# Reworked final RMSNorm tail: per-token statistics in columns, and the output scaling shared among the Vector, Scalar and GpSimd engines

A Trainium2 kernel in raw Bass, reviewed for correctness before it was run.

## The reference

~~~python
import jax, jax.numpy as jnp
from jax import lax
import numpy as np
D_MODEL = 2048
BATCH = 1
SEQ = 512
DEPTH = 1
D_PLE = 256
RMS_EPS = 1e-6
POOL_WINDOWS = (2, 4, 8, 16)
N_POOL_GROUPS = 4
POOL_GROUP_DIM = 128
D_POOL = N_POOL_GROUPS * POOL_GROUP_DIM
N_HEADS = 12
QK_NOPE_DIM = 128
QK_ROPE_DIM = 64
QK_HEAD_DIM = QK_NOPE_DIM + QK_ROPE_DIM
V_HEAD_DIM = 128
Q_LORA_RANK = 512
KV_LORA_RANK = 512
D_ATTN = N_HEADS * V_HEAD_DIM
ROPE_THETA = 10000.0
Q_BLOCK = 128
D_MIX = D_POOL + D_ATTN
D_IN = D_POOL + Q_LORA_RANK + KV_LORA_RANK + QK_ROPE_DIM
PEER_HEADS = 8
PEER_N_KEYS = 128
PEER_N_EXPERTS = PEER_N_KEYS * PEER_N_KEYS
PEER_TOPK = 16
PEER_HALF_DIM = 128
PEER_QUERY_DIM = 2 * PEER_HALF_DIM
PEER_TOKEN_CHUNK = 128
PEER_V_SCALE = 0.5
kernel_name = "hymba_pool_mla_peer_block"
def rmsnorm(x, g):
    xf = x.astype(jnp.float32)
    y = xf * lax.rsqrt(jnp.mean(xf * xf, axis=-1, keepdims=True) + RMS_EPS)
    return (y * g.astype(jnp.float32)).astype(x.dtype)
def rope_tables(positions):
    inv_freq = ROPE_THETA ** (-jnp.arange(0, QK_ROPE_DIM, 2, dtype=jnp.float32) / QK_ROPE_DIM)
    ang = positions.astype(jnp.float32)[..., None] * inv_freq
    return jnp.cos(ang), jnp.sin(ang)
def apply_rope(x, cos, sin):
    half = x.shape[-1] // 2
    x1, x2 = x[..., :half], x[..., half:]
    c = cos.astype(x.dtype)
    s = sin.astype(x.dtype)
    return jnp.concatenate([x1 * c - x2 * s, x2 * c + x1 * s], axis=-1)
def pool_mixer(xp, pool_w, pool_scale):
    b, s, _ = xp.shape
    xg = xp.astype(jnp.float32).reshape(b, s, N_POOL_GROUPS, POOL_GROUP_DIM)
    csum = jnp.cumsum(xg, axis=1)
    t = jnp.arange(s)
    outs = []
    for gi, w in enumerate(POOL_WINDOWS):
        c = csum[:, :, gi]
        lag = jnp.pad(c[:, :s - w], ((0, 0), (w, 0), (0, 0)))
        cnt = jnp.minimum(t + 1, w).astype(jnp.float32)[None, :, None]
        outs.append((c - lag) / cnt - xg[:, :, gi])
    pooled = jnp.stack(outs, axis=2).astype(xp.dtype)
    mixed = jnp.einsum('bsgc,gcd->bsgd', pooled, pool_w).reshape(b, s, D_POOL)
    return mixed * pool_scale
def mla_attention(q_c, kv_c, k_r, q_norm_g, w_uq, kv_norm_g, w_ukv, cos, sin):
    b, s, _ = q_c.shape
    q = (rmsnorm(q_c, q_norm_g) @ w_uq).reshape(b, s, N_HEADS, QK_HEAD_DIM)
    q_nope = q[..., :QK_NOPE_DIM]
    q_rope = apply_rope(q[..., QK_NOPE_DIM:], cos[:, :, None], sin[:, :, None])
    kv = (rmsnorm(kv_c, kv_norm_g) @ w_ukv).reshape(b, s, N_HEADS, QK_NOPE_DIM + V_HEAD_DIM)
    k_nope = kv[..., :QK_NOPE_DIM]
    v = kv[..., QK_NOPE_DIM:]
    k_rope = apply_rope(k_r, cos, sin)
    scale = QK_HEAD_DIM ** -0.5
    outs = []
    for qb in range(s // Q_BLOCK):
        q0 = qb * Q_BLOCK
        kend = q0 + Q_BLOCK
        sc = (jnp.einsum('bqhd,bkhd->bhqk', q_nope[:, q0:kend], k_nope[:, :kend])
              + jnp.einsum('bqhr,bkr->bhqk', q_rope[:, q0:kend], k_rope[:, :kend]))
        sc = sc.astype(jnp.float32) * scale
        causal = jnp.arange(kend)[None, :] <= (q0 + jnp.arange(Q_BLOCK))[:, None]
        sc = jnp.where(causal, sc, jnp.float32(-1e30))
        pr = jax.nn.softmax(sc, axis=-1).astype(v.dtype)
        outs.append(jnp.einsum('bhqk,bkhd->bqhd', pr, v[:, :kend]))
    o = jnp.concatenate(outs, axis=1)
    return o.reshape(b, s, D_ATTN)
def peer_ffn(xn, wq, sub_keys, u, v):
    b, s, d = xn.shape
    t = b * s
    xt = xn.reshape(t, d)
    q = (xt @ wq).reshape(t, PEER_HEADS, 2, PEER_HALF_DIM)
    sc = jnp.einsum('thpc,hpnc->thpn', q, sub_keys).astype(jnp.float32)
    top_v, top_i = lax.top_k(sc, PEER_TOPK)
    kk = PEER_TOPK * PEER_TOPK
    cand_v = (top_v[:, :, 0, :, None] + top_v[:, :, 1, None, :]).reshape(t, PEER_HEADS, kk)
    cand_id = (top_i[:, :, 0, :, None] * PEER_N_KEYS + top_i[:, :, 1, None, :]).reshape(t, PEER_HEADS, kk)
    best_v, best_pos = lax.top_k(cand_v, PEER_TOPK)
    expert = jnp.take_along_axis(cand_id, best_pos, axis=-1)
    gate = jax.nn.softmax(best_v, axis=-1).astype(xn.dtype)
    n_chunks = t // PEER_TOKEN_CHUNK
    def chunk_fn(args):
        xc, ec, gc = args
        hc = jnp.einsum('cd,chkd->chk', xc, u[ec])
        ac = gc * jax.nn.gelu(hc)
        return jnp.einsum('chk,chkd->cd', ac, v[ec])
    out = lax.map(chunk_fn, (
        xt.reshape(n_chunks, PEER_TOKEN_CHUNK, d),
        expert.reshape(n_chunks, PEER_TOKEN_CHUNK, PEER_HEADS, PEER_TOPK),
        gate.reshape(n_chunks, PEER_TOKEN_CHUNK, PEER_HEADS, PEER_TOPK)))
    return out.reshape(b, s, d)
def setup_inputs(seed: int = 0) -> dict:
    key = jax.random.key(seed)
    ks = jax.random.split(key, 24)
    f32 = jnp.float32
    nrm = lambda k, shape, sc: jax.random.normal(k, shape, f32) * sc
    gain = lambda k, shape: 1.0 + 0.02 * jax.random.normal(k, shape, f32)
    L = DEPTH
    return {
        "x": jax.random.normal(ks[0], (BATCH, SEQ, D_MODEL), f32),
        "p": jax.random.normal(ks[1], (DEPTH, BATCH, SEQ, D_PLE), f32),
        "positions": jnp.broadcast_to(jnp.arange(SEQ, dtype=jnp.int32), (BATCH, SEQ)),
        "mix_norm_g": gain(ks[2], (L, D_MODEL)),
        "w_in": nrm(ks[3], (L, D_MODEL, D_IN), D_MODEL ** -0.5),
        "pool_w": nrm(ks[4], (L, N_POOL_GROUPS, POOL_GROUP_DIM, POOL_GROUP_DIM), POOL_GROUP_DIM ** -0.5),
        "pool_scale": gain(ks[5], (L, D_POOL)),
        "q_norm_g": gain(ks[6], (L, Q_LORA_RANK)),
        "w_uq": nrm(ks[7], (L, Q_LORA_RANK, N_HEADS * QK_HEAD_DIM), Q_LORA_RANK ** -0.5),
        "kv_norm_g": gain(ks[8], (L, KV_LORA_RANK)),
        "w_ukv": nrm(ks[9], (L, KV_LORA_RANK, N_HEADS * (QK_NOPE_DIM + V_HEAD_DIM)), KV_LORA_RANK ** -0.5),
        "w_o": nrm(ks[10], (L, D_MIX, D_MODEL), D_MIX ** -0.5),
        "ffn_norm_g": gain(ks[11], (L, D_MODEL)),
        "peer_wq": nrm(ks[12], (L, D_MODEL, PEER_HEADS * PEER_QUERY_DIM), D_MODEL ** -0.5),
        "peer_sub_keys": nrm(ks[13], (L, PEER_HEADS, 2, PEER_N_KEYS, PEER_HALF_DIM), PEER_HALF_DIM ** -0.5),
        "peer_u": nrm(ks[14], (L, PEER_N_EXPERTS, D_MODEL), D_MODEL ** -0.5),
        "peer_v": nrm(ks[15], (L, PEER_N_EXPERTS, D_MODEL), PEER_V_SCALE),
        "ple_norm_g": gain(ks[16], (L, D_MODEL)),
        "ple_w_gate": nrm(ks[17], (L, D_MODEL, D_MODEL), D_MODEL ** -0.5),
        "ple_w_proj": nrm(ks[18], (L, D_PLE, D_MODEL), D_PLE ** -0.5),
        "final_norm_g": gain(ks[19], (D_MODEL,)),
    }
def reference(x, p, positions, mix_norm_g, w_in, pool_w, pool_scale, q_norm_g, w_uq,
              kv_norm_g, w_ukv, w_o, ffn_norm_g, peer_wq, peer_sub_keys, peer_u, peer_v,
              ple_norm_g, ple_w_gate, ple_w_proj, final_norm_g):
    cos, sin = rope_tables(positions)
    h = x
    o1 = D_POOL
    o2 = o1 + Q_LORA_RANK
    o3 = o2 + KV_LORA_RANK
    for i in range(DEPTH):
        z = rmsnorm(h, mix_norm_g[i]) @ w_in[i]
        y_pool = pool_mixer(z[..., :o1], pool_w[i], pool_scale[i])
        y_attn = mla_attention(z[..., o1:o2], z[..., o2:o3], z[..., o3:],
                               q_norm_g[i], w_uq[i], kv_norm_g[i], w_ukv[i], cos, sin)
        h = h + jnp.concatenate([y_pool, y_attn], axis=-1) @ w_o[i]
        h = h + peer_ffn(rmsnorm(h, ffn_norm_g[i]), peer_wq[i], peer_sub_keys[i], peer_u[i], peer_v[i])
        gate = jax.nn.sigmoid(rmsnorm(h, ple_norm_g[i]) @ ple_w_gate[i])
        h = h + gate * (p[i] @ ple_w_proj[i])
    return rmsnorm(h, final_norm_g)
_drawn_inputs = setup_inputs
def setup_inputs(seed=0):
    import zlib
    import numpy as np
    out = dict(_drawn_inputs(seed))
    spreads = {}
    factors = {'pool_scale': 18.488,
     'q_norm_g': 5.738,
     'kv_norm_g': 4.477,
     'ple_norm_g': 64.0,
     'final_norm_g': 8.472,
     'ffn_norm_g': 5.907}
    for name, (base, spread) in spreads.items():
        noise = np.random.default_rng([zlib.crc32(name.encode()), seed]).standard_normal(out[name].shape)
        drawn = base * np.exp(spread * noise) if base else spread * noise
        out[name] = __import__('jax').numpy.asarray(drawn.astype(out[name].dtype))
    for name, factor in factors.items():
        out[name] = (out[name] * factor).astype(out[name].dtype)
    return out
~~~

## The kernel before

This version passed the check below.

Parts that the change does not touch are left out, as marked.

~~~python
from contextlib import ExitStack
import concourse.bass as bass
import numpy as np
from concourse import mybir
F32 = mybir.dt.float32
F32R = mybir.dt.float32r
BF16 = mybir.dt.bfloat16
U32 = mybir.dt.uint32
I32 = mybir.dt.int32
ALU = mybir.AluOpType
ACT = mybir.ActivationFunctionType
AX = mybir.AxisListType
P = 128
T = 512
D = 2048
DC = D // P
TC = T // P
EPS = 1e-6
HEADS = 12
LC = 512 // P
QK = 192
SCALE = QK ** -0.5
WINDOWS = (2, 4, 8, 16)
PH = 8
TOPK = 16
NK = 128
HK = PH * TOPK
TD = 352
TCD = TD // P + 1
TK = 32
D_PLE = 256
U_IN = 0
N_IN = 13
U_HEAD0 = U_IN + N_IN
HEAD_HALF = 6
U_V = U_HEAD0 + 1
N_V = HEADS // 4
U_HEAD = U_V + N_V - 1
U_WO = U_HEAD + HEADS
U_WQ = U_WO + DC
GROUP = 4
N_GROUPS = NK // GROUP
U_ALONE = U_WQ + 2 * PH + 2 * (PH - 1)
ALONE = 12
U_BLOCK = U_ALONE + ALONE
PAIRS = 4
PLAIN = ALONE - PAIRS
U_PEER = U_WQ + 2 * PH + N_GROUPS
PER_GROUP = 7
N_PEER = PER_GROUP * N_GROUPS
U_PROJ = U_PEER + N_PEER
U_AHEAD = U_PEER + 1 + PER_GROUP
N_AHEAD = U_PROJ - U_AHEAD
U_GATE = U_PROJ + 2
C_IDENT, C_IOTA, C_MASK, C_DUP = 0, 128, 256, 384
C_GAIN = 512
G_MIX, G_FFN, G_PLE, G_FIN, G_Q, G_KV, G_POOL = (C_GAIN + o for o in (0, 16, 32, 48, 64, 68, 72))
N_GAIN = 76
TB = 32
N_TB = TD // TB
PUT_TB = P // TB
ONE_TB = N_TB - PUT_TB
OH = 8
N_OH = ONE_TB * TB // OH
RUN = 4
ROWS = HK
EARLY = 16
PER_G = 10
ROWS_B = TK
ALL_ROWS = ROWS + ROWS_B
G_DOT = (ALL_ROWS - EARLY) // PER_G
def build_block(nc, x_t, p_t, positions, gains, consts, rope_cols, pool_inv, w_in, pool_w, w_head, w_v,
                w_o, w_q, keys, u_t, u_rows, v, w_proj, w_gate, out_t):
    ctx = ExitStack()
    with ctx:
        base = (nc.sbuf_base + 63) // 64 * 64
        h_dram = nc.dram_tensor("spilled_scores", (N_GROUPS, P, TD), F32, kind="Internal").ap()
        g_dram = nc.dram_tensor("gate_matrix", (N_TB, P, NK, TB), F32, kind="Internal").ap()
        def at(name, offset, shape, dtype=F32):
            return nc.alloc_sbuf_tensor_at(name, shape, dtype, offset=base + offset)
        K = 1024
# ... lines 82 to 174 left out
        H = TD * 4
        a_hi = [at(f"a_hi{i}", one + H * i, [P, TD], F32R) for i in range(5)]
        a_lo = [at(f"a_lo{i}", one + H * (5 + i), [P, TD], F32R) for i in range(5)]
        g_tile = [at(f"g_tile{i}", one + 10 * H + 4 * H * i, [P, N_TB, GROUP, TB]) for i in range(2)]
        h_s = at("h_s", one + 18 * H, [P, TD])
        h_g = at("h_g", one + 19 * H, [P, TD])
        h_a = at("h_a", one + 20 * H, [P, TD])
        h_pre = [at(f"h_pre{i}", one + (21 + i) * H, [P, TD]) for i in range(2)]
        row_acc = x_rows
        x_rows_b = at("x_rows_b", one + 32 * K - 256, [P, D])
        row_acc_b = x_rows_b
        stage_b = [at("stage_b0", rest + 5 * K, [P, 4, P]), at("stage_b1", one + 60 * K, [P, 4, P])]
        raw_b = [at(f"raw_b{s}", one + (56 + 4 * s) * K - 256, [P, 8, P]) for s in range(2)]
        row = [at(f"row{i}", o, [P, D]) for i, o in enumerate((8 * K, 24 * K, one + 40 * K - 256, one + 48 * K - 256))]
        pt = at("pt", one + 40 * K - 256, [P, 2, T])
        pt_hi = at("pt_hi", one + 44 * K - 256, [P, 2, T], F32R)
        pt_lo = at("pt_lo", one + 48 * K - 256, [P, 2, T], F32R)
        sq_h = [at(f"sq_h{i}", one + (52 + 2 * i) * K - 256, [P, T]) for i in range(2)]
        proj = at("proj", one, [P, DC, T])
        g_pre = at("g_pre", one + 56 * K, [P, T])
        g_sig = at("g_sig", one + 58 * K, [P, T])
        g_mul = at("g_mul", one + 60 * K, [P, T])
        bank = [ctx.enter_context(nc.psum_tensor(f"bank{i}", [P, T], F32)) for i in range(8)]
        def sem(name):
            return ctx.enter_context(nc.semaphore(name))
        raw_loaded = [sem(f"raw_loaded{s}") for s in range(2)]
        raw_ahead = [[sem(f"raw_ahead{x}{s}") for s in range(2)] for x in range(2)]
        hi_ready = sem("hi_ready")
        lo_ready = sem("lo_ready")
        weights_used = sem("weights_used")
        const_in = sem("const_in")
        small_in = sem("small_in")
        x_in = [sem(f"x_in{i}") for i in range(4)]
        consts_done = sem("consts_done")
        x1_hi_ready = sem("x1_hi_ready")
        x1_ready = sem("x1_ready")
        sq_ready = sem("sq_ready")
        x_added = sem("x_added")
# ... lines 213 to 272 left out
        e_scaled, e_gelu, e_gated, e_hi, e_ready = (
            sem(f"e_{n}") for n in ("scaled", "gelu", "gated", "hi", "ready"))
        v_done = sem("v_done")
        v_added = sem("v_added")
        fold_made, expert_b_in = sem("fold_made"), sem("expert_b_in")
        stage_ready, stage_used = sem("stage_ready"), sem("stage_used")
        stage_b_ready, stage_b_used = sem("stage_b_ready"), sem("stage_b_used")
        rows_out, col_made = sem("rows_out"), sem("col_made")
        row_in = [sem(f"row_in{i}") for i in range(4)]
        row_done = sem("row_done")
        dots_gelu, mix_ready = sem("dots_gelu"), sem("mix_ready")
        acc_turned, acc_added = sem("acc_turned"), sem("acc_added")
        p_in = sem("p_in")
        p_hi, p_ready = sem("p_hi"), sem("p_ready")
        x3_hi_ready, x3_ready, h3_sq = (sem(f"x3_{n}") for n in ("hi", "ready", "sq"))
        proj_done, act_proj_out, dve_proj_out = sem("proj_done"), sem("act_proj_out"), sem("dve_proj_out")
        gate_pre, gate_sig, gate_mul, h_end = (sem(f"gate_{n}") for n in ("pre", "sig", "mul", "end"))
        end_sq = sem("end_sq")
        fin_ready = sem("fin_ready")
        out_stored = sem("out_stored")
        PER_TOPK = 22
        ROPE_STEPS = 11
        ACC = DC + 1
        def a_slot(m, par):
            return m if m or not par else GROUP
        def head_block(j):
            return j if j < HEAD_HALF else j - HEAD_HALF + 8
        def chunk(tensor, n):
            if isinstance(n, int):
                return tensor[:, n, :]
            return tensor[:, bass.ds(n, 1), :].rearrange("p a t -> p (a t)")
        def row_loads(k):
            return k // 2 + 1 if k < EARLY else (k - EARLY) // 4 + 1 + (EARLY // 2 if k % 4 < 2 else 0)
        def a_places(g):
            return (0, 1, 2, 3, 4, 5, 6, 8) if g < 2 else (0, 1, 2, 3, 4, 6, 7, 9)
        def b_places(g):
            return (7, 9, 10, 11) if g < 2 else (5, 8)
# ... lines 310 to 320 left out
        U_SPARE, U_HOME = U_ALONE + 2, peer_unit(N_GROUPS - 1, 0)
        def place(u, slot, rows=False):
            if slot == 0 and (U_SPARE <= u < U_HOME if isinstance(u, int) else rows):
                return 2
# ... lines 325 to 329 left out
        def _(sp):
            def load_unit(u, halves, parts=(0, 1)):
                for s in parts:
# ... lines 333 to 335 left out
                    sp.dma_start(dst, src).then_inc(raw_loaded[s], 16)
            def load_peer(g, k, par, halves, first=False):
                if first:
                    return load_unit(peer_unit(g, k), halves(raw))
# ... lines 340 to 346 left out
            def v_part(g, quarter, raw=raw):
                vr = v.rearrange("(g m e) (q c) -> g q e m c", g=N_GROUPS, m=GROUP, q=4)
                return lambda s: (raw[s][:, :, :].rearrange("p (m c) e -> p m (c e)", m=2),
                                  vr[g, quarter, :, 2 * s:2 * s + 2, :])
            sp.dma_start(gain[:, :], gains).then_inc(small_in, 16)
            for i in range(4):
                if i < 2:
                    load_unit(0, packed(w_in, 0), parts=(i,))
                sp.dma_start(h[:, 4 * i:4 * i + 4, :], x_t[:, 4 * i:4 * i + 4, :]).then_inc(x_in[i], 16)
            sp.dma_start(ident[:, :], consts[:, C_IDENT:C_IDENT + P]).then_inc(const_in, 16)
            sp.dma_start(iota[:, :], consts[:, C_IOTA:C_IOTA + P]).then_inc(const_in, 16)
            sp.dma_start(mask_f[:, :], consts[:, C_MASK:C_MASK + P]).then_inc(const_in, 16)
# ... lines 359 to 361 left out
            sp.dma_start(pool_wt[:, :, :], pool_w).then_inc(const_in, 16)
            sp.dma_start(pos_i[:, :], positions.to_broadcast([P, T])).then_inc(const_in, 16)
            with sp.Fori(1, N_IN) as n:
                load_unit(n, packed(w_in, n))
# ... lines 366 to 414 left out
            def load_g(g, par):
# ... lines 416 to 418 left out
                sp.dma_start(h_pre[par][:, :], h_dram[g]).then_inc(h_in[par], 16)
            def peer_group(g, par, first=False, last=False):
                if not first:
                    for m in range(1, GROUP - 1):
# ... lines 423 to 430 left out
                for q in range(4):
                    load_peer(g, 3 + q - (1 if last else 0), par, lambda b: v_part(g, q, b), first=first)
            load_g(0, 0)
            peer_group(0, 0, first=True)
            sp.wait_ge(g_stored[0], 16 * ((ONE_TB + 1) // 2))
            sp.wait_ge(stage_b_used, 4)
            peer_group(1, 1)
            with sp.Fori(1, N_GROUPS // 2 - 1) as g2:
                peer_group(2 * g2, 0)
                peer_group(2 * g2 + 1, 1)
            peer_group(N_GROUPS - 2, 0)
            sp.wait_ge(row_done, 2 * ALL_ROWS)
            sp.dma_start(pt[:, :, :], p_t).then_inc(p_in, 16)
            peer_group(N_GROUPS - 1, 1, last=True)
            for n in range(2):
                load_unit(U_PROJ + n, packed(w_proj, n))
            with sp.Fori(0, DC) as n:
                load_unit(n + U_GATE, packed(w_gate, n))
            for i in range(DC // 2):
                sp.wait_ge(fin_ready, 2 * i + 2)
                sp.dma_start(out_t[:, 2 * i:2 * i + 2, :], proj[:, 2 * i:2 * i + 2, :]).then_inc(out_stored, 16)
            sp.wait_ge(out_stored, 16 * (DC // 2))
        @block.tensor
        def _(pe):
            def passes(out, blk, slot, m_hi, m_lo, first, last):
                pe.matmul(out, w_hi[slot][:, blk, :], m_hi, start=first, stop=False)
                pe.matmul(out, w_hi[slot][:, blk, :], m_lo, start=False, stop=False)
                return pe.matmul(out, w_lo[slot][:, blk, :], m_hi, start=False, stop=last)
            def half_in(u, s):
                pe.wait_ge(lo_ready, 2 * u + 1 + s)
            def unit(u, slot, out, x_hi, x_lo, before=None, quarter_done=None):
                for b in range(16):
                    if b % 8 == 0:
                        half_in(u, b // 8)
                    if before:
                        before(b)
                    mm = passes(out, b, slot, x_hi(b), x_lo(b), b == 0, b == 15)
                    if b == 15:
                        mm.then_inc(weights_used, 1)
                    if quarter_done and b % 4 == 3:
                        quarter_done(b // 4)
            def all_x1(tensor):
                return lambda b: tensor[:, b, :]
            def dense_x2(tensor):
                return lambda b: tensor[:, b, 0:TD]
            def unit_x1(u, slot, k, **more):
                unit(u, slot, bank[k][:, :], all_x1(x1_hi), all_x1(x1_lo), **more)
            def unit_x2(u, slot, k, **more):
                unit(u, slot, bank[k][:, :], all_x1(x2_hi), all_x1(x2_lo), **more)
            def unit_dense(u, slot, k, **more):
                unit(u, place(u, slot, rows=True), bank[k][:, 0:TD], dense_x2(x2_hi), dense_x2(x2_lo), **more)
            def in_unit(u, slot):
# ... lines 483 to 487 left out
            def x_sum(quarter):
                if quarter == 1:
                    pe.wait_ge(x_added, 2)
                    pe.matmul(bank[7][:, :], ones[:, :], x_acc[0][:, :], start=True, stop=False)
                    pe.matmul(bank[7][:, :], ones[:, :], x_acc[1][:, :], start=False, stop=True).then_inc(stat_sum, 1)
            unit_x1(0, 0, 0, before=lambda b: pe.wait_ge(x1_ready, b + 1))
            unit_x1(1, 1, 1)
# ... lines 495 to 498 left out
            def latent_sum(i):
                pe.wait_ge(lat_sq, i + 1)
                pe.wait_ge(stat_var, i + 1)
                for c in range(LC):
                    mm = pe.matmul(bank[7][:, :], ones[:, :], sq_l[:, c, :], start=(c == 0), stop=(c == LC - 1))
                mm.then_inc(stat_sum, 1)
            latent_sum(0)
            with pe.Fori(0, 2) as i:
# ... lines 507 to 514 left out
            def project(part, u, slot, out, lat):
                for c in range(LC):
# ... lines 517 to 519 left out
                    mm = passes(out[:, :], blk, slot, l_hi[lat][:, c, :], l_lo[lat][:, c, :], c == 0, c == LC - 1)
                mm.then_inc((q_done, r_done, weights_used)[part], 1)
            def scores(hd):
                pe.wait_ge(act_proj, 2 * hd + 2)
# ... lines 524 to 532 left out
            def turn_probs(hd, t):
# ... lines 534 to 539 left out
                for c in range(t + 1):
                    mm = pe.transpose(out[:, c * P:(c + 1) * P], prob[:, t * (t + 1) // 2 + c, :], ident[:, :])
                mm.then_inc(turned, 1)
            def mix_head(hd, par):
                pe.wait_ge(dve_turned, 2 * hd + 2)
# ... lines 545 to 693 left out
            def g_group(q, s, first=False):
                pe.wait_ge(oh_g, q + 1)
                for half in range(2):
# ... lines 697 to 699 left out
                    for t in range(4):
                        o = 4 * half + t
                        for part in range(3):
                            mm = pe.matmul(out[:, t * P:(t + 1) * P],
                                           one_ij[s][:, OH + o, :, :].rearrange("p a r -> p (a r)"),
                                           one_g[s][:, OH * part + o, :, :].rearrange("p a r -> p (a r)"),
                                           start=part == 0, stop=part == 2)
                    mm.then_inc(g_done, 1)
            def g_pair(b):
                for j in range(2):
# ... lines 710 to 720 left out
            def turn_acc(i):
                if i >= 2:
                    pe.wait_ge(acc_added, i - 1)
                for j in range(4):
                    c = 4 * i + j
                    mm = pe.transpose(bank[6 + i % 2][:, j * P:(j + 1) * P], row_acc[:, c * P:(c + 1) * P], ident[:, :])
                mm.then_inc(acc_turned, 1)
            def fold_acc_b():
                pe.wait_ge(acc_added, 3)
                for c in range(DC):
                    mm = pe.matmul(bank[6][:, c * TK:(c + 1) * TK], row_acc_b[:, c * P:(c + 1) * P], fold[:, :],
                                   start=True, stop=True)
                mm.then_inc(acc_turned, 1)
            for b in range(PAIRS):
                g_pair(b)
# ... lines 736 to 738 left out
            def first_product(u, slot, b, scaled):
                if scaled is not None:
                    pe.wait_ge(e_scaled, scaled)
                unit_dense(u, slot, b)
            def second_product(g, par, q, u, slot, first=False):
                if q == 0:
                    pe.wait_ge(e_ready, GROUP * g + GROUP)
                half_in(u, 0)
                half_in(u, 1)
                for c in range(4):
                    if not (first and q == 0):
                        pe.wait_ge(v_added, 16 * g + 4 * q - 3 + c)
                    for m in range(GROUP):
                        a = a_slot(m, par)
                        mm = passes(bank[2 + c][:, 0:TD], 4 * m + c, slot, a_hi[a][:, :], a_lo[a][:, :],
                                    m == 0, m == GROUP - 1)
                    mm.then_inc(v_done if c < 3 else weights_used, 1)
            def peer_group(g, par, first=False, last=False, turn=False):
                for k, scaled in enumerate((g * GROUP, g * GROUP + 1, g * GROUP + 3)[:2 if last else 3]):
                    first_product(peer_unit(g, k), peer_slot(k, par), (1 + k + par) % 2,
# ... lines 759 to 780 left out
            for n in range(DC):
# ... lines 782 to 784 left out
                if n >= 4:
                    pe.wait_ge(dve_proj_out if n % 2 else act_proj_out, n // 2 - 1)
                elif n >= 2:
                    pe.wait_ge(v_added, 16 * N_GROUPS - 5 + n)
                for c in range(2):
                    mm = passes(bank[n % 4][:, :], b + c, u % 2, pt_hi[:, c, :], pt_lo[:, c, :], c == 0, c == 1)
                mm.then_inc(weights_used if n % 8 == 7 else proj_done, 1)
            pe.wait_ge(x3_ready, DC)
            pe.wait_ge(act_proj_out, DC // 2)
            pe.wait_ge(dve_proj_out, DC // 2)
            unit_x2(U_GATE, U_GATE % 2, 0)
            pe.wait_ge(acc_step, 2 * ACC)
            pe.matmul(bank[7][:, :], ones[:, :], acc[:, :], start=True, stop=True).then_inc(stat_sum, 1)
            unit_x2(U_GATE + 1, (U_GATE + 1) % 2, 1)
            with pe.Fori(1, DC // 2) as i:
                for k in range(2):
                    pe.wait_ge(gate_pre, 2 * i + k - 1)
                    unit_x2(2 * i + k + U_GATE, (U_GATE + k) % 2, k)
            pe.wait_ge(acc_step, 3 * ACC)
            pe.matmul(bank[7][:, :], ones[:, :], acc[:, :], start=True, stop=True).then_inc(stat_sum, 1)
        @block.scalar
        def _(act):
            def hi(u, slot, halves=(0, 1), n=8, ahead=0):
                slot = place(u, slot)
                for s in halves:
                    act.wait_ge(raw_loaded[s], 16 * u + (16 - 16 * ahead))
                    if s == 0 and not (isinstance(u, int) and u < 2):
                        act.wait_ge(weights_used, u - 1)
                    act.activation(w_hi[slot][:, 8 * s:8 * s + n, :], raw[s][:, 0:n, :], ACT.Copy)\
                       .then_inc(hi_ready, 1)
            def hi_peer(g, k, par, halves=(0, 1), first=False):
                u, slot = peer_unit(g, k), peer_slot(k, par)
                if first:
                    return hi(u, slot, halves)
                slot = place(u, slot, rows=True)
                if isinstance(u, int) and U_HOME <= u < U_HOME + 2:
                    act.wait_ge(row_done, 2 * ALL_ROWS)
                x = ahead_buffer(k, par)
                for s in halves:
                    act.wait_ge(raw_ahead[x][s], ahead_loaded(g, k, par))
                    if s == 0:
                        act.wait_ge(weights_used, u - 1)
                    act.activation(w_hi[slot][:, 8 * s:8 * s + 8, :], raw_two[x][s][:, :, :], ACT.Copy).then_inc(hi_ready, 1)
            def alone():
                act.wait_ge(small_in, 16)
            def std(k, buf):
                act.wait_ge(stat_var, k + 1)
                act.activation(buf[:, :], buf[:, :], ACT.Sqrt).then_inc(stat_std, 1)
# ... lines 833 to 841 left out
            for c in range(DC):
                if c == 12:
                    hi(2, 0)
                act.activation(sq_x[:, c, :], h[:, c, :], ACT.Square).then_inc(sq_ready, 1)
            hi(3, 1)
            std(0, rinv)
# ... lines 848 to 851 left out
            def latent_sq(i):
                act.wait_ge(in_out, 4 * i + 4)
                act.activation(sq_l[:, :, :], z[:, 4 * i:4 * i + 4, :], ACT.Square).then_inc(lat_sq, 1)
            def latent_hi(i):
                for c in range(LC):
                    act.wait_ge(lat_norm, 4 * i + c + 1)
                    act.activation(l_hi[i][:, c, :], z[:, 4 * i + c, :], ACT.Copy).then_inc(lat_hi, 1)
            hi(6, 0)
            latent_sq(0)
# ... lines 861 to 870 left out
            act.wait_ge(key_sum, 1)
            act.activation(key_r[:, :], bank[6][:, :], ACT.Copy).then_inc(key_ready, 1)
            hi(U_HEAD0, U_HEAD0 % 2, n=HEAD_HALF)
            def head_q(hd):
                act.wait_ge(q_done, hd + 1)
                act.activation(q_n[:, :], bank[0][:, :], ACT.Copy, scale=SCALE).then_inc(act_proj, 1)
            def head_k(u):
                act.wait_ge(weights_used, u + 1)
                act.activation(k_n[:, :], bank[0][:, :], ACT.Copy).then_inc(act_proj, 1)
            def head_turned(hd, t):
                act.wait_ge(turned, 4 * hd + t + 1)
# ... lines 882 to 884 left out
            def head_mixed(hd, y):
                alone()
                act.wait_ge(mixed, hd + 1)
                act.activation(y, bank[6][:, :], ACT.Copy).then_inc(y_hi, 1)
            def head_exp(hd):
                for t in range(TC):
# ... lines 891 to 1074 left out
            def rows_evict_b(i):
                act.wait_ge(stage_b_used, i + 1)
                if i == 0:
                    act.wait_ge(g_stored[0], 16 * ((ONE_TB + 1) // 2))
                    act.wait_ge(g_stored[1], 16 * (ONE_TB // 2))
                act.activation(x_rows_b[:, 4 * P * i:4 * P * (i + 1)], bank[6 + i % 2][:, :], ACT.Copy).then_inc(rows_out, 1)
            def gelu(j):
                act.wait_ge(e_scaled, j + 1)
                act.activation(h_g[:, :], h_s[:, :], ACT.Gelu_apprx_tanh).then_inc(e_gelu, 1)
            def gated_hi(j, a):
                act.wait_ge(e_gated, j + 1)
                act.activation(a_hi[a][:, :], h_a[:, :], ACT.Copy).then_inc(e_hi, 1)
            def activate(j, a):
                gelu(j)
                gated_hi(j, a)
            def third_hi(c):
                act.wait_ge(v_added, 16 * (N_GROUPS - 1) + c + 1)
                act.wait_ge(acc_added, 5)
                act.activation(x2_hi[:, c, :], h[:, c, :], ACT.Copy,
                               scale=gain[:, G_PLE - C_GAIN + c:G_PLE - C_GAIN + c + 1]).then_inc(x3_hi_ready, 1)
                if c >= 2:
                    act.wait_ge(acc_step, ACC + c)
                act.activation(sq_h[c % 2][:, :], h[:, c, :], ACT.Square).then_inc(h3_sq, 1)
            def peer_group(g, par, first=False, last=False):
                p = g * GROUP + 1
                def between(k, j, a):
# ... lines 1101 to 1147 left out
            act.wait_ge(row_done, ALL_ROWS)
            act.activation(mix[:, :], dots[:, :], ACT.Gelu_apprx_tanh, scale=rinv_col[:, 0:1]).then_inc(dots_gelu, 1)
            act.activation(mix_b[:, :], dots_b[:, :], ACT.Gelu_apprx_tanh, scale=rinv_col[:, 2:3]).then_inc(dots_gelu, 1)
            with act.Fori(G_DOT // 2, N_GROUPS // 2 - 1) as g2:
                peer_group(2 * g2, 0)
# ... lines 1153 to 1155 left out
            for c in range(2):
                act.activation(pt_hi[:, c, :], pt[:, c, :], ACT.Copy).then_inc(p_hi, 1)
            peer_group(N_GROUPS - 1, 1, last=True)
            hi(U_PROJ + 1, (U_PROJ + 1) % 2, ahead=N_AHEAD)
            for n in range(0, DC, 2):
                if n == 8:
                    hi(U_GATE, U_GATE % 2, ahead=N_AHEAD)
                act.wait_ge(proj_done, n + 1 - n // 8)
                act.activation(proj[:, n, :], bank[n % 4][:, :], ACT.Copy).then_inc(act_proj_out, 1)
            hi(U_GATE + 1, (U_GATE + 1) % 2, ahead=N_AHEAD)
            std(4, rinv)
            def gate_out(n, k, more=True):
                if more:
                    hi(n + U_GATE + 1, (U_GATE + 1 + k) % 2, ahead=N_AHEAD)
                act.wait_ge(gate_pre, n + 1)
                act.activation(g_sig[:, :], g_pre[:, :], ACT.Sigmoid).then_inc(gate_sig, 1)
                alone()
                act.wait_ge(h_end, n + 1)
                act.activation(bank[2 + k][:, :], chunk(h, n), ACT.Square).then_inc(end_sq, 1)
            act.wait_ge(gate_pre, 1)
            act.activation(g_sig[:, :], g_pre[:, :], ACT.Sigmoid).then_inc(gate_sig, 1)
            act.wait_ge(h_end, 1)
            act.activation(bank[2][:, :], h[:, 0, :], ACT.Square).then_inc(end_sq, 1)
            with act.Fori(0, (DC - 2) // 2) as i:
                gate_out(2 * i + 1, 1)
                gate_out(2 * i + 2, 0)
            gate_out(DC - 1, 1, more=False)
            std(5, rinv)
        @block.vector
        def _(dve):
            def lo(u, slot, halves=(0, 1), n=8):
                slot = place(u, slot)
                for s in halves:
                    dve.wait_ge(hi_ready, 2 * u + s + 1)
                    dve.tensor_tensor(w_lo[slot][:, 8 * s:8 * s + n, :], raw[s][:, 0:n, :],
                                      w_hi[slot][:, 8 * s:8 * s + n, :].bitcast(F32), ALU.subtract)\
                       .then_inc(lo_ready, 1)
            def lo_peer(g, k, par, halves=(0, 1), first=False):
                u, slot = peer_unit(g, k), peer_slot(k, par)
                if first:
                    return lo(u, slot, halves)
                slot = place(u, slot, rows=True)
                x = ahead_buffer(k, par)
                for s in halves:
                    dve.wait_ge(hi_ready, 2 * u + s + 1)
                    dve.tensor_tensor(w_lo[slot][:, 8 * s:8 * s + 8, :], raw_two[x][s][:, :, :],
                                      w_hi[slot][:, 8 * s:8 * s + 8, :].bitcast(F32), ALU.subtract).then_inc(lo_ready, 1)
            def inverse(k, buf, n):
                dve.wait_ge(stat_sum, k + 1)
                dve.tensor_scalar(buf[:, :], bank[7][:, :], 1.0 / n, EPS, ALU.mult, ALU.add).then_inc(stat_var, 1)
                dve.wait_ge(stat_std, k + 1)
                dve.reciprocal(buf[:, :], buf[:, :]).then_inc(stat_inv, 1)
                dve.wait_ge(stat_inv, k + 1)
            dve.memset(ones[:, :], 1.0).then_inc(consts_done, 1)
            for c in range(DC):
                if c % 4 == 0 and c < 8:
# ... lines 1212 to 1216 left out
            dve.wait_ge(const_in, 16 * 8)
            dve.tensor_copy(ident_b[:, :], ident[:, :]).then_inc(consts_done, 1)
            dve.tensor_copy(mask_b[:, :], mask_f[:, :]).then_inc(consts_done, 1)
            dve.tensor_copy(ident_r[:, :], ident[:, :]).then_inc(consts_done, 1)
            dve.tensor_reduce(fold[:, :], ident[:, :].rearrange("p (q t) -> p t q", t=TK), AX.X, ALU.add)\
               .then_inc(fold_made, 1)
# ... lines 1223 to 1226 left out
            def in_evict(u, slot):
                dve.wait_ge(weights_used, u + 1)
                dve.tensor_tensor(chunk(z, u), bank[slot][:, :], rinv[:, :], ALU.mult).then_inc(in_out, 1)
            add_squares(0)
            lo(2, 0)
# ... lines 1232 to 1385 left out
            LOWEST = -3.0e38
# ... lines 1387 to 1728 left out
            for n in range(1, DC, 2):
                if n == 9:
                    lo(U_GATE, U_GATE % 2)
                if n % 8 == 7:
                    dve.wait_ge(weights_used, U_PROJ + n // 8 + 1)
                else:
                    dve.wait_ge(proj_done, n + 1 - n // 8)
                dve.tensor_copy(proj[:, n, :], bank[n % 4][:, :]).then_inc(dve_proj_out, 1)
            lo(U_GATE + 1, (U_GATE + 1) % 2)
            inverse(4, rinv, D)
            acc_clear()
            def gate_out(n, k, more=True):
                if more:
                    lo(n + U_GATE + 1, (U_GATE + 1 + k) % 2)
                dve.wait_ge(weights_used, n + U_GATE + 1)
                dve.tensor_tensor(g_pre[:, :], bank[k][:, :], rinv[:, :], ALU.mult).then_inc(gate_pre, 1)
                dve.wait_ge(gate_sig, n + 1)
                dve.tensor_tensor(g_mul[:, :], g_sig[:, :], chunk(proj, n), ALU.mult).then_inc(gate_mul, 1)
                dve.wait_ge(gate_mul, n + 1)
                dve.tensor_tensor(chunk(h, n), chunk(h, n), g_mul[:, :], ALU.add).then_inc(h_end, 1)
                acc_add(2, n, 2 + k, end_sq)
            gate_out(0, 0, more=False)
            with dve.Fori(0, (DC - 2) // 2) as i:
                gate_out(2 * i + 1, 1)
                gate_out(2 * i + 2, 0)
            gate_out(DC - 1, 1, more=False)
            inverse(5, rinv, D)
            for c in range(DC):
                dve.scalar_tensor_tensor(proj[:, c, :], h[:, c, :],
                                         gain[:, G_FIN - C_GAIN + c:G_FIN - C_GAIN + c + 1], rinv[:, :],
                                         ALU.mult, ALU.mult).then_inc(fin_ready, 1)
        @block.gpsimd
        def _(pool):
            pool.memset(zeros[:, :], 0.0).then_inc(zeros_made, 1)
            steps = [0]
            def win_do(ins):
                steps[0] += 1
                ins.then_inc(win_step, 1)
                pool.wait_ge(win_step, steps[0])
            for g, w in enumerate(WINDOWS):
                if g:
                    pool.wait_ge(pooled, g)
                pool.wait_ge(in_out, 10 + g)
                src, i = z[:, 9 + g, :], 0
                for e in range(g + 1):
                    s = 2 ** e
                    win_do(pool.tensor_tensor(win[i][:, s:T], src[:, s:T], src[:, 0:T - s], ALU.add))
                    win_do(pool.tensor_copy(win[i][:, 0:s], src[:, 0:s]))
                    src, i = win[i][:, :], 1 - i
                win_do(pool.tensor_scalar(win[i][:, w:T], src[:, w:T], 1.0 / w, None, ALU.mult))
                win_do(pool.tensor_tensor(win[i][:, 0:w], src[:, 0:w], p_inv[:, g, 0:w], ALU.mult))
                pool.tensor_tensor(z[:, 9 + g, :], win[i][:, :], z[:, 9 + g, :], ALU.subtract).then_inc(pooled, 1)
            def copy_v(hd, k):
                pool.tensor_copy(v_h[k][:, :, :].rearrange("p c d -> p (c d)"), chunk(v_all, hd + 4))\
                    .then_inc(v_copied, 1)
            pool.wait_ge(v_out, 4 * N_V)
            copy_v(0, 0)
            copy_v(1, 1)
            with pool.Fori(1, HEADS // 2) as i:
                for k in range(2):
                    pool.wait_ge(mixed, 2 * i + k - 1)
                    copy_v(2 * i + k, k)
            def put_gate_of(hd, k):
                if k == 0:
                    pool.wait_ge(topk_step, PER_TOPK * (hd + 1))
                    if hd:
                        pool.wait_ge(gates_put, 16 * TOPK * hd)
                pool.indirect_dma_start(g_dram.rearrange("b j i t -> (b j i t)").unsqueeze(1),
                                        bass.IndirectOffsetOnAxis(ap=cell[:, hd, k:k + 1], axis=0),
                                        put_gate[:, hd, k:k + 1], None, compute_op=ALU.add)\
                    .then_inc(gates_put, 16)
            def load_row(n, index=None, table=None):
                b = n % 2 if n < EARLY else n % 4
                if n < EARLY + 2:
# ... lines 1803 to 1807 left out
                if before >= 0:
                    pool.wait_ge(row_done, before + 1)
                if index is None:
                    index, table = expert[:, n // TOPK, n % TOPK:n % TOPK + 1], u_rows
                pool.indirect_dma_start(row[b][:, :], None, table, bass.IndirectOffsetOnAxis(ap=index, axis=0))\
                    .then_inc(row_in[b], 16)
            def load_group(g, a_from, b_from, table, start=0):
                for n in range(start, 12 if g < 2 else 10):
# ... lines 1816 to 1821 left out
                    load_row(first_place(g) + n, index, table)
            pool.wait_ge(zeros_stored, 16 * 2 * PUT_TB)
            for hd in range(PH - 1):
                for k in range(TOPK):
                    put_gate_of(hd, k)
                    if hd == PH - 2 and k == TOPK // 2:
                        pool.wait_ge(rows_out, 4)
                        pool.wait_ge(weights_used, U_SPARE)
                        load_row(0)
                        load_row(1)
            for k in range(2, EARLY + 2):
                if k < EARLY:
                    put_gate_of(PH - 1, k - 2)
                load_row(k)
            for k in range(EARLY - 2, TOPK):
                put_gate_of(PH - 1, k)
            for s in range(2):
                pool.wait_ge(g_stored[s], 16 * ((ONE_TB + 1 - s) // 2))
            pool.wait_ge(expert_b_in, 16 * 8)
            pool.wait_ge(g_in[0], 16)
            for g in range(G_DOT):
                load_group(g, EARLY + 8 * g, 4 * g if g < 2 else 4 + 2 * g, u_rows, start=0 if g else 2)
            for g in range(G_DOT, N_GROUPS - 2):
                load_group(g, 8 * (g - G_DOT), 2 * (g - G_DOT), v)
            for c in range(DC):
                pool.wait_ge(h3_sq, c + 1)
                pool.wait_ge(acc_step, ACC + c + 1)
                pool.tensor_tensor(acc[:, :], acc[:, :], sq_h[c % 2][:, :], ALU.add).then_inc(acc_step, 1)
def _units(w, rows, cols):
    return np.ascontiguousarray(w.reshape(rows, P, cols, P).transpose(2, 1, 0, 3))
def _columns(g):
    return np.asarray(g).reshape(-1, P).T
def _constants():
    c = np.zeros((P, 4 * P), np.float32)
    r = np.arange(P)
    c[:, C_IDENT:C_IDENT + P] = np.eye(P)
    c[:, C_IOTA:C_IOTA + P] = r
    c[:, C_MASK:C_MASK + P] = np.where(r[None, :] <= r[:, None], 0.0, -1e30)
    c[:, C_DUP:C_DUP + P] = (r[:, None] % 64 == r[None, :] % 64)
    return c
def _rope_columns():
    freq = np.float32(10000.0) ** (-np.arange(0, 64, 2, dtype=np.float32) / np.float32(64))
    phase = np.repeat(np.array([np.pi / 2, np.pi / 2, np.pi, 0.0]), 32)
    return np.stack([np.tile(freq, 4), phase, np.arange(P) // TB * float(P * NK * TB) + np.arange(P) % TB], 1).astype(np.float32)
def _pool_inverse():
    t = np.arange(16)
    return np.broadcast_to(np.stack([1.0 / np.minimum(t + 1, w) for w in WINDOWS])[None], (P, 4, 16)).astype(np.float32)
def kernel(x, p, positions, mix_norm_g, w_in, pool_w, pool_scale, q_norm_g, w_uq, kv_norm_g, w_ukv, w_o,
# ... lines 1870 to 1903 left out
    aps = {n: nc.dram_tensor(f"in_{n}", v.shape, mybir.dt.from_np(v.dtype), kind="ExternalInput").ap()
           for n, v in arrays.items()}
    out = nc.dram_tensor("out_t", (P, DC, T), F32, kind="ExternalOutput").ap()
# ... lines 1907 to 1910 left out
~~~

## The change

The change shortens the kernel's tail after the last gate chunk. The last chunk's squares go to SBUF and enter the sum as a second accumulating matmul, so the final `acc_add` is skipped. The token sums land as a [P, 4] column block, which makes the square root and reciprocal tiny, and a matmul of `ones` with a diagonal spreads the result back over all partitions. Output chunks 0 to 3 are pre-scaled by the gain on the Scalar engine and finished on GpSimd, while the Vector engine does chunks 4 to 15.

~~~diff
--- before.py
+++ after.py
@@ -190,8 +190,11 @@
         pt_hi = at("pt_hi", one + 44 * K - 256, [P, 2, T], F32R)
         pt_lo = at("pt_lo", one + 48 * K - 256, [P, 2, T], F32R)
         sq_h = [at(f"sq_h{i}", one + (52 + 2 * i) * K - 256, [P, T]) for i in range(2)]
         proj = at("proj", one, [P, DC, T])
+        fin_diag = at("fin_diag", one + 32 * K, [P, 4, P])
+        fin_sq = at("fin_sq", one + 34 * K, [P, T])
+        fin_rinv = at("fin_rinv", one + 36 * K, [P, T])
         g_pre = at("g_pre", one + 56 * K, [P, T])
         g_sig = at("g_sig", one + 58 * K, [P, T])
         g_mul = at("g_mul", one + 60 * K, [P, T])
         bank = [ctx.enter_context(nc.psum_tensor(f"bank{i}", [P, T], F32)) for i in range(8)]
@@ -287,8 +290,11 @@
         x3_hi_ready, x3_ready, h3_sq = (sem(f"x3_{n}") for n in ("hi", "ready", "sq"))
         proj_done, act_proj_out, dve_proj_out = sem("proj_done"), sem("act_proj_out"), sem("dve_proj_out")
         gate_pre, gate_sig, gate_mul, h_end = (sem(f"gate_{n}") for n in ("pre", "sig", "mul", "end"))
         end_sq = sem("end_sq")
+        fin_summed, fin_var, fin_std, fin_inv, fin_diag_ready, fin_spread = (
+            sem(f"fin_{n}") for n in ("summed", "var", "std", "inv", "diag_ready", "spread"))
+        fin_scaled, fin_copied, fin_pool = sem("fin_scaled"), sem("fin_copied"), sem("fin_pool")
         fin_ready = sem("fin_ready")
         out_stored = sem("out_stored")
         PER_TOPK = 22
         ROPE_STEPS = 11
@@ -445,10 +451,13 @@
             for n in range(2):
                 load_unit(U_PROJ + n, packed(w_proj, n))
             with sp.Fori(0, DC) as n:
                 load_unit(n + U_GATE, packed(w_gate, n))
-            for i in range(DC // 2):
-                sp.wait_ge(fin_ready, 2 * i + 2)
+            for i in (2, 3, 0, 4, 5, 6, 1, 7):
+                if i < 2:
+                    sp.wait_ge(fin_pool, 2 * i + 2)
+                else:
+                    sp.wait_ge(fin_ready, 2 * i - 2)
                 sp.dma_start(out_t[:, 2 * i:2 * i + 2, :], proj[:, 2 * i:2 * i + 2, :]).then_inc(out_stored, 16)
             sp.wait_ge(out_stored, 16 * (DC // 2))
         @block.tensor
         def _(pe):
@@ -799,10 +808,19 @@
             with pe.Fori(1, DC // 2) as i:
                 for k in range(2):
                     pe.wait_ge(gate_pre, 2 * i + k - 1)
                     unit_x2(2 * i + k + U_GATE, (U_GATE + k) % 2, k)
-            pe.wait_ge(acc_step, 3 * ACC)
-            pe.matmul(bank[7][:, :], ones[:, :], acc[:, :], start=True, stop=True).then_inc(stat_sum, 1)
+            pe.wait_ge(acc_step, 3 * ACC - 1)
+            pe.wait_ge(end_sq, DC)
+            for t in range(4):
+                pe.matmul(bank[7][:, 2 * t:2 * t + 2], acc[:, t * P:(t + 1) * P], ones[:, 0:2], start=True, stop=False)
+                mm = pe.matmul(bank[7][:, 2 * t:2 * t + 2], fin_sq[:, t * P:(t + 1) * P], ones[:, 0:2],
+                               start=False, stop=True)
+            mm.then_inc(fin_summed, 1)
+            pe.wait_ge(fin_diag_ready, 1)
+            for t in range(4):
+                mm = pe.matmul(bank[6][:, t * P:(t + 1) * P], ones[:, :], fin_diag[:, t, :], start=True, stop=True)
+            mm.then_inc(fin_spread, 1)
         @block.scalar
         def _(act):
             def hi(u, slot, halves=(0, 1), n=8, ahead=0):
                 slot = place(u, slot)
@@ -1170,18 +1188,24 @@
                 act.wait_ge(gate_pre, n + 1)
                 act.activation(g_sig[:, :], g_pre[:, :], ACT.Sigmoid).then_inc(gate_sig, 1)
                 alone()
                 act.wait_ge(h_end, n + 1)
-                act.activation(bank[2 + k][:, :], chunk(h, n), ACT.Square).then_inc(end_sq, 1)
+                act.activation(bank[2 + k][:, :] if more else fin_sq[:, :], chunk(h, n), ACT.Square).then_inc(end_sq, 1)
             act.wait_ge(gate_pre, 1)
             act.activation(g_sig[:, :], g_pre[:, :], ACT.Sigmoid).then_inc(gate_sig, 1)
             act.wait_ge(h_end, 1)
             act.activation(bank[2][:, :], h[:, 0, :], ACT.Square).then_inc(end_sq, 1)
             with act.Fori(0, (DC - 2) // 2) as i:
                 gate_out(2 * i + 1, 1)
                 gate_out(2 * i + 2, 0)
+            for c in range(4):
+                act.activation(proj[:, c, :], h[:, c, :], ACT.Copy,
+                               scale=gain[:, G_FIN - C_GAIN + c:G_FIN - C_GAIN + c + 1]).then_inc(fin_scaled, 1)
             gate_out(DC - 1, 1, more=False)
-            std(5, rinv)
+            act.wait_ge(fin_var, 1)
+            act.activation(rinv_col[:, :], rinv_col[:, :], ACT.Sqrt).then_inc(fin_std, 1)
+            act.wait_ge(fin_spread, 1)
+            act.activation(fin_rinv[:, :], bank[6][:, :], ACT.Copy).then_inc(fin_copied, 1)
         @block.vector
         def _(dve):
             def lo(u, slot, halves=(0, 1), n=8):
                 slot = place(u, slot)
@@ -1745,18 +1769,27 @@
                 dve.wait_ge(gate_sig, n + 1)
                 dve.tensor_tensor(g_mul[:, :], g_sig[:, :], chunk(proj, n), ALU.mult).then_inc(gate_mul, 1)
                 dve.wait_ge(gate_mul, n + 1)
                 dve.tensor_tensor(chunk(h, n), chunk(h, n), g_mul[:, :], ALU.add).then_inc(h_end, 1)
-                acc_add(2, n, 2 + k, end_sq)
+                if not isinstance(n, int) or n < DC - 1:
+                    acc_add(2, n, 2 + k, end_sq)
             gate_out(0, 0, more=False)
             with dve.Fori(0, (DC - 2) // 2) as i:
                 gate_out(2 * i + 1, 1)
                 gate_out(2 * i + 2, 0)
             gate_out(DC - 1, 1, more=False)
-            inverse(5, rinv, D)
-            for c in range(DC):
+            dve.wait_ge(fin_summed, 1)
+            dve.tensor_scalar(rinv_col[:, :], bank[7][:, 0:8].rearrange("p (t a) -> p t a", a=2)[:, :, 0],
+                              1.0 / D, EPS, ALU.mult, ALU.add).then_inc(fin_var, 1)
+            dve.wait_ge(fin_std, 1)
+            dve.reciprocal(rinv_col[:, :], rinv_col[:, :]).then_inc(fin_inv, 1)
+            dve.wait_ge(fin_inv, 1)
+            dve.tensor_tensor(fin_diag[:, :, :], ident[:, None, :].to_broadcast([P, 4, P]),
+                              rinv_col[:, :].unsqueeze(2).to_broadcast([P, 4, P]), ALU.mult).then_inc(fin_diag_ready, 1)
+            dve.wait_ge(fin_spread, 1)
+            for c in range(4, DC):
                 dve.scalar_tensor_tensor(proj[:, c, :], h[:, c, :],
-                                         gain[:, G_FIN - C_GAIN + c:G_FIN - C_GAIN + c + 1], rinv[:, :],
+                                         gain[:, G_FIN - C_GAIN + c:G_FIN - C_GAIN + c + 1], bank[6][:, :],
                                          ALU.mult, ALU.mult).then_inc(fin_ready, 1)
         @block.gpsimd
         def _(pool):
             pool.memset(zeros[:, :], 0.0).then_inc(zeros_made, 1)
@@ -1846,8 +1879,12 @@
             for c in range(DC):
                 pool.wait_ge(h3_sq, c + 1)
                 pool.wait_ge(acc_step, ACC + c + 1)
                 pool.tensor_tensor(acc[:, :], acc[:, :], sq_h[c % 2][:, :], ALU.add).then_inc(acc_step, 1)
+            pool.wait_ge(fin_scaled, 4)
+            pool.wait_ge(fin_copied, 1)
+            for c in range(4):
+                pool.tensor_tensor(proj[:, c, :], proj[:, c, :], fin_rinv[:, :], ALU.mult).then_inc(fin_pool, 1)
 def _units(w, rows, cols):
     return np.ascontiguousarray(w.reshape(rows, P, cols, P).transpose(2, 1, 0, 3))
 def _columns(g):
     return np.asarray(g).reshape(-1, P).T
~~~

## The check

The check is the build for the chip, then a run in the instruction-level simulator with its race detector on. The run must end, and the outputs must be finite and agree with the reference within bounds. The ways it can end:

A. it passes
B. a data race: two accesses to the same memory (SBUF, PSUM or DRAM) that nothing orders, a PSUM bank conflict among them
C. a semaphore race: a wait that different increments can meet, or an increment or clear that is not ordered with a wait and can change what the wait sees
D. deadlock or hang: instructions wait on each other for ever, whether the build finds the cycle, the simulator stops, or the run times out
E. NaN or inf turns up in an output or on the way
F. wrong values: finite, but they differ from the reference by more than the check allows
G. a read of memory that was never written or still holds another tile's data, or an access out of bounds
H. the build refuses the kernel: no space, an operand or instruction that the hardware rules do not allow, or a check of the builder such as low-precision accumulation
I. the chip stops the program with an error

## The review, before the run

**PSUM bank 6, the place that deserves the least trust.** The tensor engine writes the spread 1/rms into `bank[6]` and raises `fin_spread` once. Two engines wait for that same value.
- The Scalar engine runs `act.wait_ge(fin_spread, 1)` and then `act.activation(fin_rinv[:, :], bank[6][:, :], ACT.Copy)`.
- The Vector engine runs `dve.wait_ge(fin_spread, 1)` and then twelve `scalar_tensor_tensor` instructions with `bank[6][:, :]` as an input.

Nothing orders the two. `fin_copied` is waited on only by GpSimd. Both reads cover 128 partitions and 512 columns. The copy lasts roughly 0.6 µs and the Vector stream several microseconds, so they start together and overlap.

The Trainium skill (PSUM — Partial Sum Buffer) says two engines on one bank and quadrant collide even when both only read. It reports this for a Scalar read against a Vector read in every measured run. An ordinary read/write race check would let it through; a check of bank conflicts would not. No line closes this. `dve.wait_ge(fin_copied, 1)`, or a second bank for one reader, would.

**Bank 7.** `inverse(4, ...)` reads it before the Vector engine's `acc_clear`, and the tensor engine rewrites it after `acc_step` reaches 3*17-1 = 50. The four two-column groups run one after another. Each `start=True` clears only written bits of groups already finished, as in `fold_acc_b`. The Vector read waits on `fin_summed`. Safe.

**Counts.**
- `acc_step`: 34 before the phase, one clear, then adds for n = 0..14, giving 50. The guard skips n = 15 only, because loop registers are not ints.
- `end_sq`: 16 increments, and the tensor engine waits for `DC`. This covers the write of `fin_sq`.
- `fin_ready`: 12 increments for c = 4..15. The waits `2 * i - 2` for i = 2..7 are 2 to 12.
- `fin_pool`: 4 increments, with waits of 2 and 4.
- `out_stored`: eight DMAs still give 128.
- `fin_scaled` reaches 4, and the remaining new semaphores are raised once. No cycle is visible.

**`proj` chunks 0 to 3.** The Scalar engine overwrites them after `gate_out(14, 0)`, which waited for `h_end` 15. The Vector reads of those chunks come before their own `h_end`, so the overwrite is ordered. `h[:, 0:4, :]` is final by then. GpSimd waits for `fin_scaled` 4 and `fin_copied` 1, and the stores wait for `fin_pool`. Safe.

**SBUF reuse.** `proj` ends at `one + 32 K`. The new tiles fill 32 K to 38 K, inside the old `x_rows_b` (32 K-256 to 40 K-256) and below `pt`. The last reader of `row_acc_b` is `fold_acc_b`, and `third_hi` waits for `acc_added` 5 after it. Safe.

**`rinv_col`.** Its declaration is not shown. Its use as `[:, 0:1]` and `[:, 2:3]` fits four columns filled in pairs. It is live during PEER, so the tail tiles at `one` should not overlap it. Its old readers finish long before. The chain `fin_var`, `fin_std`, `fin_inv` orders the in-place steps.

**`ident` and `ones`.** `ident` is still needed by `turn_acc` and `ones` by the earlier sums, so both are alive.

**Shapes and rules.** The strided read `bank[7][:, 0:8]` gives [P, 4]. The diagonal product broadcasts both operands to [P, 4, P]. Each Vector instruction takes at most one PSUM tensor, and GpSimd touches only SBUF. Nine more semaphores should fit, although the full list is hidden.

**Numerics.** `acc` plus `fin_sq` against `ones` is the same sum of squares as before. `ones.T @ diag` has one nonzero term per output. Chunks 0 to 3 multiply by gain and then by 1/rms, the same product as in the other chunks. Nothing new can become NaN, and no unwritten column is read.

The one open suspicion is the pair of unsynchronised readers of bank 6. Whether the check counts reads against reads decides the result.

A 0.38, B 0.49, C 0.02, D 0.02, E 0.01, F 0.02, G 0.02, H 0.03, I 0.01

Forecast: B

## The result

The version failed with a data race.

~~~text
PsumBankConflict: PSUM bank conflict (core 0): Activation READ(bank6) and the earlier DVE READ(bank6) both use PSUM bank 6, partitions 0-31, and nothing orders them: the earlier instruction is DVE instruction #3169 and engine Activation is only synchronized with DVE instructions through #3157. Two engines may not access one 2048-byte PSUM bank within the same 32-partition quadrant at the same time, reads included and whether or not their bytes overlap (here partitions 0-127 on DVE and 0-127 on Activation): the bank is one single-ported RAM per partition and the hardware does not arbitrate. On trn2 the NEFF runs to completion and NRT reports TRAINIUM_NC_ERROR_TYPE_PSUM_COLLISION (NRT_EXEC_COMPLETED_WITH_ERR, code 1004), a colliding read can return corrupted data and a colliding Activation or DVE write is mostly dropped; measured for every pairing of a PE write, an Activation read or write and a DVE read or write in one block, clean across quadrants and across banks. Order the two with a semaphore wait, or put them on different banks. (neuron-cc's scheduler fences such pairs, in a pass concourse does not run; Tile serializes the accesses to each PSUM bank.)
Prior Instruction I-12671 : DVE TensorScalarPtr out=[dt.float32@proj_190_set+7680:[[8192, 128], [1, 512]]] in=[dt.float32@h_55_set+7680:[[8192, 128], [1, 512]], dt.float32@gain_66_set+63:[[76, 128], [1, 1]], dt.float32@bank6_set:[[512, 128], [1, 512]]] op0=AluOpType.mult reverse0=False op1=AluOpType.mult reverse1=False apply_transpose=False is_tensor_scalar_addr=False is_scalar_tensor_tensor=True is_tensor_tensor_scan=False negate_second_output=False  update:S[fin_ready]++1
Current Instruction I-9380 : ACT Activation wait:S[fin_spread]>=1 out=[dt.float32@fin_rinv_193_set:[[512, 128], [1, 512]]] in=[dt.float32@bank6_set:[[512, 128], [1, 512]], 0, 1, 0] func=ActivationFunctionType.Copy  update:S[fin_copied]++1
~~~

## The repair

A later version passed the same check. Against the failing version:

~~~diff
--- before.py
+++ after.py
@@ -811,21 +811,22 @@
                     unit_x2(2 * i + k + U_GATE, (U_GATE + k) % 2, k)
             pe.wait_ge(acc_step, 3 * ACC - 1)
             pe.wait_ge(end_sq, DC)
             for t in range(4):
                 pe.matmul(bank[7][:, 2 * t:2 * t + 2], acc[:, t * P:(t + 1) * P], ones[:, 0:2], start=True, stop=False)
                 mm = pe.matmul(bank[7][:, 2 * t:2 * t + 2], fin_sq[:, t * P:(t + 1) * P], ones[:, 0:2],
                                start=False, stop=True)
             mm.then_inc(fin_summed, 1)
             pe.wait_ge(fin_diag_ready, 1)
-            for t in range(4):
-                mm = pe.matmul(bank[6][:, t * P:(t + 1) * P], ones[:, :], fin_diag[:, t, :], start=True, stop=True)
-            mm.then_inc(fin_spread, 1)
+            for out in (bank[6], bank[5]):
+                for t in range(4):
+                    mm = pe.matmul(out[:, t * P:(t + 1) * P], ones[:, :], fin_diag[:, t, :], start=True, stop=True)
+                mm.then_inc(fin_spread, 1)
         @block.scalar
         def _(act):
             def hi(u, slot, halves=(0, 1), n=8, ahead=0):
                 slot = place(u, slot)
                 for s in halves:
                     act.wait_ge(raw_loaded[s], 16 * u + (16 - 16 * ahead))
                     if s == 0 and not (isinstance(u, int) and u < 2):
                         act.wait_ge(weights_used, u - 1)
                     act.activation(w_hi[slot][:, 8 * s:8 * s + n, :], raw[s][:, 0:n, :], ACT.Copy)\
@@ -1197,20 +1198,20 @@
             with act.Fori(0, (DC - 2) // 2) as i:
                 gate_out(2 * i + 1, 1)
                 gate_out(2 * i + 2, 0)
             for c in range(4):
                 act.activation(proj[:, c, :], h[:, c, :], ACT.Copy,
                                scale=gain[:, G_FIN - C_GAIN + c:G_FIN - C_GAIN + c + 1]).then_inc(fin_scaled, 1)
             gate_out(DC - 1, 1, more=False)
             act.wait_ge(fin_var, 1)
             act.activation(rinv_col[:, :], rinv_col[:, :], ACT.Sqrt).then_inc(fin_std, 1)
-            act.wait_ge(fin_spread, 1)
-            act.activation(fin_rinv[:, :], bank[6][:, :], ACT.Copy).then_inc(fin_copied, 1)
+            act.wait_ge(fin_spread, 2)
+            act.activation(fin_rinv[:, :], bank[5][:, :], ACT.Copy).then_inc(fin_copied, 1)
         @block.vector
         def _(dve):
             def lo(u, slot, halves=(0, 1), n=8):
                 slot = place(u, slot)
                 for s in halves:
                     dve.wait_ge(hi_ready, 2 * u + s + 1)
                     dve.tensor_tensor(w_lo[slot][:, 8 * s:8 * s + n, :], raw[s][:, 0:n, :],
                                       w_hi[slot][:, 8 * s:8 * s + n, :].bitcast(F32), ALU.subtract)\
                        .then_inc(lo_ready, 1)
~~~

## Which parts matter

Each of these was run through the same check:

- only the part of the repair at lines 820 to 822 (from `for t in range(4):`) of the failing version: failed with a data race, as before
- only the part of the repair at lines 1206 to 1207 (from `act.wait_ge(fin_spread, 1)`) of the failing version: deadlocked ("DeadlockException: Deadlock detected! / simulate(): machine quiescent with 10 timeline(s) still parked — deadlock: /   core 0 I-1033: parked on SemWait { wait: SyncWait { sync_type: semaphore, id: 235, ant_name: Some("fin_pool"), wait_mode: sem_ge_imm, wait_value: Some(2), wait_reg: None }, receive_overhead_ns: 0 }")

## Why

**The fault.** After the change, one semaphore value releases two readers of one PSUM bank. The tensor engine spreads 1/rms with four matmuls into `bank[6]` and ends with `mm.then_inc(fin_spread, 1)`. Two engines then wait for that same 1:
- Scalar: `act.wait_ge(fin_spread, 1)`, then `act.activation(fin_rinv[:, :], bank[6][:, :], ACT.Copy).then_inc(fin_copied, 1)`.
- Vector: `dve.wait_ge(fin_spread, 1)`, then twelve `dve.scalar_tensor_tensor` instructions, c = 4 to 15, each with `bank[6][:, :]` as an input.

Only GpSimd waits for `fin_copied`, and only the stores wait for `fin_ready`. So neither reader waits for the other. The old tail did not have this shape. Only the Vector engine read the sum in PSUM, and the scaling took `rinv` from SBUF.

**How the message follows.** The Vector instruction it prints reads the gain at column 63 and writes `proj` at offset 7680. Since `G_FIN - C_GAIN` is 48 and 7680 / 512 is 15, this is c = 15, the last of the twelve. The Scalar instruction is the copy into `fin_rinv`.

The message says the Scalar engine is synchronized with Vector instructions only through #3157, and 3169 − 3157 = 12. If the numbers are consecutive there and waits are not counted, #3158 to #3169 are the twelve reads. #3157 is then the product that raises `fin_diag_ready`. That fits the code: the Scalar engine's latest edge from the Vector engine before the copy runs through `fin_spread`, which the tensor engine raises after `pe.wait_ge(fin_diag_ready, 1)`. All twelve reads lie beyond that edge.

**The repair.** Two parts belong together.
- The tensor engine repeats the four matmuls for `(bank[6], bank[5])` and raises `fin_spread` after each set.
- The Scalar engine waits for 2 and copies from `bank[5]`. The Vector engine still waits for 1 and reads `bank[6]`.

The readers now use different banks. Of the other engines' PSUM accesses, the writes to `bank[5]` can overlap only the Vector reads of `bank[6]`, and the Scalar copy starts after the last of those writes. This cures the conflict, because the shared bank is gone. It does not merely silence the check. It costs four more matmuls.

**What the partial runs show.**
- The tensor-engine part alone fails with the same race. The Scalar engine still waits for 1 and still reads `bank[6]`, so the second copy of the data is unused.
- The Scalar part alone deadlocks. In code order, the tensor engine's last instruction raises `fin_spread` to 1 and nothing raises it again. At the Scalar engine's end, the wait for 2 stands before the copy that would raise `fin_copied`. At GpSimd's end, `pool.wait_ge(fin_copied, 1)` stands before the products that raise `fin_pool`. In the sync engine's store loop over `(2, 3, 0, 4, 5, 6, 1, 7)`, the entry i = 0 waits for `fin_pool` 2. So the sync engine waits for GpSimd, GpSimd for the Scalar engine, and the Scalar engine for an increment that does not exist. The parked wait printed is the sync engine's wait for `fin_pool` 2. This hang belongs to the half repair, not to the failing version.

The rest of the change was kept unaltered and passed: the column statistics, the skipped last `acc_add`, the pre-scaled chunks, the new SBUF tiles and the store order.

**Not settled.** A single `dve.wait_ge(fin_copied, 1)` ahead of the Vector loop should also order the two reads on one bank (not run). Waiting for 1 while copying from `bank[5]` would let the copy start before that bank is written (not run). The message shows a missing order. It does not show how far the two reads overlapped in simulated time.

## On a chip

Yes, it would probably do harm. The Trainium skill (PSUM — Partial Sum Buffer) reports that Scalar reads against Vector reads on one bank and quadrant raised `PSUM_COLLISION` in every measured run, with status 1004 and mostly wrong data for the colliding readers, so both `fin_rinv` and some of the Vector engine's output chunks could be corrupted. This kernel itself was not run on a chip.

## The review in hindsight

The review was right in letter and in cause. The deciding step was to list who waits on `fin_spread`, find the same value 1 on two engines, and then look for any edge between the copy and the Vector loop: "`fin_copied` is waited on only by GpSimd." It then applied the rule that reads against reads collide in PSUM, instead of setting the pair aside because neither one writes.

The weak point is the confidence. It left A at 0.38 because "Whether the check counts reads against reads decides the result", although the rule it had just cited includes such pairs. The code settled the rest: both reads cover 128 partitions and 512 columns, both start on the same increment, and the Vector stream lasts twelve instructions.

Both cures it named fit the evidence. A second bank for one reader is the repair that passed, and the extra wait on `fin_copied` was not run. The counts it worked out for `acc_step`, `end_sq`, `fin_ready`, `fin_pool` and `out_stored` lie in code the repair kept, and the repaired version passed.

## What to carry to other kernels

When a change gives a PSUM result a second reader on another engine, ask what orders the two readers, not only what orders each behind the matmul. The Trainium skill (PSUM — Partial Sum Buffer) counts a Scalar read and a Vector read of one bank and quadrant as a collision. Order them with a semaphore or give each its own bank; with a second bank, check also that its earlier users are done and that its reader waits for the write to it. When a repair adds a producer step and raises a wait value, make both edits together: here one half left the race and the other half hung.
